# A change to a kernel

A Trainium2 kernel in Tile. Each change is traced through the code before it is run; then its result is given, and at the end why.

## The inputs

From the reference program:

~~~python
D_MODEL = 1024
BATCH = 1
SEQ = 1024
DEPTH = 1
DEC_BATCH = 1
DEC_SEQ = 64
PAST_LEN = 1024
CHUNK = 64
Q_BLOCK = 128
HEAD_DIM = 64
DIFF_HEADS = 4
SB_HEADS = 8
DIFF_WIDTH = DIFF_HEADS * 2 * HEAD_DIM
SB_WIDTH = SB_HEADS * HEAD_DIM
MIX_WIDTH = DIFF_WIDTH + SB_WIDTH
IN_WIDTH = 3 * MIX_WIDTH
D_FF = 4 * D_MODEL
EPS = 1e-6
NEG = -1e30
kernel_name = 'hymba_diff_stickbreaking_streaming_step'
_drawn_inputs = setup_inputs
def setup_inputs(seed: int = 0) -> dict:
    key = jax.random.key(seed)
    ks = jax.random.split(key, 24)
    f32 = jnp.float32
    nrm = lambda k, shape, s: jax.random.normal(k, shape, f32) * s
    gain = lambda k, shape: 1.0 + 0.1 * jax.random.normal(k, shape, f32)
    return {
        'x_prompt': nrm(ks[0], (BATCH, SEQ, D_MODEL), 1.0),
        'x_sample': nrm(ks[1], (DEC_BATCH, DEC_SEQ, D_MODEL), 1.0),
        'c_prompt': nrm(ks[2], (BATCH, D_MODEL), 1.0),
        'c_sample': nrm(ks[3], (DEC_BATCH, D_MODEL), 1.0),
        'cache_diff_k': nrm(ks[4], (DEPTH, DEC_BATCH, PAST_LEN, DIFF_HEADS, 2 * HEAD_DIM), 1.0),
        'cache_diff_v': nrm(ks[5], (DEPTH, DEC_BATCH, PAST_LEN, DIFF_HEADS, 2 * HEAD_DIM), 1.0),
        'cache_sb_k': nrm(ks[6], (DEPTH, DEC_BATCH, PAST_LEN, SB_HEADS, HEAD_DIM), 1.0),
        'cache_sb_v': nrm(ks[7], (DEPTH, DEC_BATCH, PAST_LEN, SB_HEADS, HEAD_DIM), 1.0),
        'w_ada': nrm(ks[8], (DEPTH, D_MODEL, 6 * D_MODEL), 0.2 * D_MODEL ** -0.5),
        'b_ada': nrm(ks[9], (DEPTH, 6 * D_MODEL), 0.02),
        'g_pre_mix': gain(ks[10], (DEPTH, D_MODEL)),
        'g_post_mix': gain(ks[11], (DEPTH, D_MODEL)),
        'w_in': nrm(ks[12], (DEPTH, D_MODEL, IN_WIDTH), D_MODEL ** -0.5),
        'lambda_q1': nrm(ks[13], (DEPTH, HEAD_DIM), 0.1),
        'lambda_k1': nrm(ks[14], (DEPTH, HEAD_DIM), 0.1),
        'lambda_q2': nrm(ks[15], (DEPTH, HEAD_DIM), 0.1),
        'lambda_k2': nrm(ks[16], (DEPTH, HEAD_DIM), 0.1),
        'diff_subln_g': gain(ks[17], (DEPTH, 2 * HEAD_DIM)),
        'w_out': nrm(ks[18], (DEPTH, MIX_WIDTH, D_MODEL), MIX_WIDTH ** -0.5),
        'g_pre_ffn': gain(ks[19], (DEPTH, D_MODEL)),
        'g_post_ffn': gain(ks[20], (DEPTH, D_MODEL)),
        'w_up': nrm(ks[21], (DEPTH, D_MODEL, D_FF), D_MODEL ** -0.5),
        'w_down': nrm(ks[22], (DEPTH, D_FF, D_MODEL), D_FF ** -0.5),
    }
def setup_inputs(seed=0):
    import zlib
    import numpy as np
    out = dict(_drawn_inputs(seed))
    spreads = {}
    factors = {'cache_sb_k': 8.0,
     'cache_sb_v': 5.734,
     'g_post_mix': 4.371,
     'lambda_q1': 8.0,
     'lambda_k1': 8.0,
     'lambda_q2': 8.0,
     'lambda_k2': 8.0,
     'diff_subln_g': 5.767,
     'g_pre_ffn': 3.845,
     'g_post_ffn': 4.733}
    for name, (base, spread) in spreads.items():
        noise = np.random.default_rng([zlib.crc32(name.encode()), seed]).standard_normal(out[name].shape)
        drawn = base * np.exp(spread * noise) if base else spread * noise
        out[name] = __import__('jax').numpy.asarray(drawn.astype(out[name].dtype))
    for name, factor in factors.items():
        out[name] = (out[name] * factor).astype(out[name].dtype)
    return out
~~~

## The kernel

This version passes the check below. Parts that the changes do not touch are left out, as marked.

~~~python
from contextlib import ExitStack
from itertools import chain
import numpy as np
import concourse.bass as bass
import concourse.tile as tile
from concourse import mybir
from concourse.masks import make_identity
F32 = mybir.dt.float32
F32R = mybir.dt.float32r
BF16 = mybir.dt.bfloat16
AF = mybir.ActivationFunctionType
ALU = mybir.AluOpType
P = 128
D = 1024
KT = D // P
TP = 1024
TS = 64
PAST = 1024
DFF = 4096
EPS = 1e-6
LAM_INIT = 0.2
BIG = 1e30
GRP = ((0, 384), (384, 384), (768, 320))
NTT = 9
def fr(ap):
    return ap.bitcast(F32)
def build(tc, I, O):
    nc = tc.nc
    ctx = ExitStack()
    sb = ctx.enter_context(tc.tile_pool(name="sb", bufs=1))
    pp = ctx.enter_context(tc.tile_pool(name="pp", bufs=2, space=bass.MemoryType.PSUM))
    dr = ctx.enter_context(tc.tile_pool(name="dr", bufs=1, space=bass.MemoryType.DRAM))
    at = tc.tile_pool(name="at", bufs=1)
    atp = at.__enter__()
    BUFS = dict(h=6, w=6, raw=3, qk=10, v=2, s=11)
    def big(name, tag, shape, dt=F32R):
        return sb.tile(shape, dt, tag=tag, name=name, bufs=BUFS[tag])
    def small(shape, name, tag, dt=F32, bufs=2):
        return sb.tile(shape, dt, tag=tag, name=name, bufs=bufs)
    def brief(shape, name, tag, dt=F32, bufs=2):
        return atp.tile(shape, dt, tag=tag, name=name, bufs=bufs)
    def bank(name, tag):
        return pp.tile([P, 512], F32, tag=tag, name=name)
    load = nc.sync.dma_start
    mm = nc.tensor.matmul
    def split(src, hi, lo, eh=None, el=None):
        (eh or nc.scalar.copy)(hi, src)
        (el or nc.vector).tensor_tensor(lo, src, fr(hi), ALU.subtract)
    def halves(name, n=2):
        return [big(f"{name}_{i}", "s", [P, 512], F32) for i in range(n)]
    ident = sb.tile([P, P], F32, name="ident")
    make_identity(nc, ident)
    mhalf = sb.tile([P, 1], F32, name="mhalf")
# ... lines 54 to 56 left out
    def rstd(ss, rows, name, add=EPS, inv=1.0 / D):
        r = small([P, 1], name, "rs", bufs=4)
        nc.gpsimd.tensor_scalar(r[:rows], ss, inv, add, ALU.mult, ALU.add)
        nc.gpsimd.tensor_tensor(r[:rows], r[:rows], mhalf[:rows], ALU.pow)
        return r
    def sumsq(srcs, rows, name, scratch):
        ss = small([P, 2], name, "ss", bufs=4)
        for i, (a, jk) in enumerate(zip(srcs, scratch)):
            nc.scalar.activation(jk[:rows, : a.shape[-1]], a, AF.Square, accum_out=ss[:rows, i : i + 1])
        if len(srcs) == 2:
            nc.gpsimd.tensor_tensor(ss[:rows, 0:1], ss[:rows, 0:1], ss[:rows, 1:2], ALU.add)
        return ss[:rows, 0:1]
    x_p = I["x_prompt"].rearrange("b t d -> (b t) d")
    x_s = I["x_sample"].rearrange("b t d -> (b t) d")
    def x_rows(m):
        return (x_p[m * P : (m + 1) * P, :], P) if m < 8 else (x_s, TS)
    def load_halves(tiles, src, rows):
        for i, t in enumerate(tiles):
            load(t[:rows], src[:, 512 * i : 512 * i + 512])
    def group_tiles(name):
        return [[big(f"{name}{c}{g}", "h", [P, KT, 384]) for c in "hl"] for g in range(3)]
    def load_x(m):
        src, rows = x_rows(m)
        if m < 3:
            xs = halves(f"x{m}")
            load_halves(xs, src, rows)
        else:
            x = big(f"x{m}", "qk" if m < 8 else "v", [P, 1024], F32)
            load(x[:rows], src)
            xs = [x[:, :512], x[:, 512:]]
        return xs
    xn = [load_x(m) for m in range(3)]
    cs = brief([65, P], "cs", "mx", bufs=1)
    colT = sb.tile([P, 24], F32, name="colT")
    colE = brief([P, 24], "colE", "ms", bufs=1)
    for r0, a in (
        (49, I["c_prompt"]), (57, I["c_sample"]), (24, I["g_pre_mix"]), (0, I["g_pre_ffn"]),
        (32, I["b_ada"][:, : 2 * D]), (8, I["b_ada"][:, 3 * D : 5 * D]), (48, I["diff_subln_g"]),
    ):
        load(cs[r0 : r0 + a.shape[1] // P], a.rearrange("o (k p) -> (o k) p", p=P))
    sel = sb.tile([5, 2], F32, name="sel")
    load(sel, I["sel"])
    def norm_rows(xs, rows, name):
        xn = halves("xn" + name)
        r = rstd(sumsq([x[:rows] for x in xs], rows, "ss" + name, xn), rows, "rs" + name)
        for x, y in zip(xs, xn):
            nc.scalar.activation(y[:rows], x[:rows], AF.Copy, scale=r[:rows])
        return xn
    def norm_inplace(xs, m):
        rows = x_rows(m)[1]
        jk = [small([P, 512], f"jk{m}{i}", "ah") for i in range(2)]
        r = rstd(sumsq([x[:rows] for x in xs], rows, f"ssa{m}", jk), rows, f"rsa{m}")
        for x in xs:
            nc.vector.tensor_scalar(x[:rows], x[:rows], r[:rows], None, ALU.mult)
    def rows_T(x, rows, name, tag="tr"):
        ps = bank(f"pt{name}", tag)
        for i in range(4):
            nc.tensor.transpose(ps[:, i * P : i * P + rows], x[:rows, i * P : (i + 1) * P], ident[:rows, :rows])
        return ps.rearrange("p (k c) -> p k c", k=4)[:, :, :rows]
    ps = bank("pcol", "pj")
    nc.tensor.transpose(ps[:, :65], cs, ident[:65, :65])
    cv = ps[:, 49:65].rearrange("p (j k) -> p k j", j=2)
    sc = sb.tile([P, KT, 2], F32, name="sc")
    nc.scalar.activation(sc, cv, AF.Sigmoid)
    nc.vector.tensor_tensor(sc, sc, cv, ALU.mult)
    nc.vector.tensor_copy(colT, ps[:, :24])
    nc.vector.tensor_copy(colE, ps[:, 24:48])
    gsub = sb.tile([P, 1], F32, name="gsub")
    nc.vector.tensor_scalar(gsub, ps[:, 48:49], 1.0 - LAM_INIT, None, ALU.mult)
    sc4 = sb.tile([P, KT, 4], F32R, name="sc4")
    nc.scalar.copy(sc4[:, :, 0:2], sc)
    nc.vector.tensor_tensor(sc4[:, :, 2:4], sc, fr(sc4[:, :, 0:2]), ALU.subtract)
    gD = dr.tile([2, 4, 5, 256], F32, name="gD")
    w_ada = I["w_ada"][0].rearrange("(k p) n -> p k n", p=P)
    def ada_rows(c0, n, name, early=False, late=(), exact=()):
        ps = bank("pa" + name, "pj")
        w = 1024 // n
        for q in range(KT // w):
            raw = big(f"ar{name}{q}", "qk" if early else "raw", [P, w, n], F32)
            load(raw, w_ada[:, w * q : w * q + w, c0 : c0 + n])
            if q not in exact:
                hi, lo = big(f"ah{name}{q}", "w", [P, w, n]), big(f"al{name}{q}", "w", [P, w, n])
                split(raw, hi, lo, el=nc.vector if early or q else nc.gpsimd)
            if q == 1 and late:
                late.pop()()
            for i in range(w):
                k = w * q + i
                if q in exact:
                    mm(ps[0:2, :n], lhsT=sc[:, k, :], rhs=raw[:, i, :], start=(k == 0), stop=(k == 7))
                else:
                    mm(ps[0:4, :n], lhsT=sc4[:, k, :], rhs=hi[:, i, :], start=(k == 0), stop=False)
                    mm(ps[0:4, :n], lhsT=sc4[:, k, :], rhs=lo[:, i, :], start=False, stop=(k == 7))
                yield n / (600 if q in exact else 1200)
        return ps
    def modulation(first, n, cols, name, early=False):
        A = sb.tile([P, KT, 2], F32, name="A" + name)
        B = sb.tile([P, KT, 2], F32, name="B" + name)
        w = n // P
        late = []
        def columns(ps, q, part, c0, nm):
            R = big("R" + nm, "s", [P, 512], F32) if early else brief([5, 256], "R" + nm, "R", bufs=1)
            nc.vector.tensor_copy(R[0:4, :n], ps[0:4, :n])
            ps = bank("pc" + nm, "pj")
            for i in range(w):
                mm(ps[:, 2 * i : 2 * i + 2], lhsT=R[0:4, i * P : (i + 1) * P], rhs=sel[0:4, 0:2], start=True, stop=True)
            col = lambda c: cols[:, c : c + w].unsqueeze(2).broadcast_to([P, w, 2])
            o = (B, A)[part][:, w * q : w * q + w, :]
            nc.vector.tensor_tensor(o, ps[:, 0 : 2 * w].rearrange("p (k j) -> p k j", j=2), col(8 + (c0 - first) // P), ALU.add)
            if part:
                nc.vector.scalar_tensor_tensor(o, o, 1.0, col(w * q), ALU.add, ALU.mult)
        def gen():
            for q in range(D // n):
                for part in range(2):
                    nm = f"{name}{q}{part}"
                    c0 = first + D * part + n * q
                    ps = yield from ada_rows(c0, n, nm, early, late, (3,) if early else ())
                    late.append(lambda a=(ps, q, part, c0, nm): columns(*a))
                    if not early:
                        late.pop()()
                        yield None
            if late:
                late.pop()()
        return A, B, gen()
    def gate_rows(first, name, slot, exact=()):
        for q in range(4):
            c0 = first + 256 * q
            ps = yield from ada_rows(c0, 256, f"{name}{q}", exact=exact)
            n = 2 if exact else 4
            R = brief([5, 256], f"R{name}{q}", "R", bufs=1)
            if exact:
                nc.vector.memset(R, 0.0)
            load(R[4:5, :], I["b_ada"][:, c0 : c0 + 256])
            nc.vector.tensor_copy(R[0:n], ps[0:n, :256])
            load(gD[slot, q], R)
            yield None
    def gate(gpost, name, slot, tag):
        GG = big("G" + name, tag, [P, 2, 1024], F32)
        for j, rows in ((0, P), (1, TS)):
            load(GG[:rows, j], gpost[0].partition_broadcast(rows))
        R = big(f"RG{name}", "raw", [5, 4, 256], F32)
        load(R, gD[slot].rearrange("q r c -> r q c"))
        for half in range(2):
            cols = slice(512 * half, 512 * half + 512)
            for j, rows in ((0, P), (1, TS)):
                ps = bank(f"pg{name}{half}{rows}", "pj")
                mm(ps[:rows, :], lhsT=sel[:, j : j + 1].broadcast_to([5, rows]), rhs=R[:, 2 * half : 2 * half + 2], start=True, stop=True)
                nc.vector.tensor_tensor(GG[:rows, j, cols], ps[:rows, :], GG[:rows, j, cols], ALU.mult)
        return GG
    for m in range(3):
        norm_inplace(xn[m], m)
    xp = [[rows_T(xn[m][half], P, f"a{m}{half}", ("tr", "qk", "pv")[m]) for half in range(2)] for m in range(3)]
    A1, B1, ada1 = modulation(0, 512, colE, "m1", True)
    def split_T(x, half, dst, m, rows, el=None):
        g, off = m // 3, (m % 3) * P
        ks = slice(4 * half, 4 * half + 4)
        hi, lo = (a[:, ks, off : off + rows] for a in dst[g])
        split(x[:, :, :rows], hi, lo, el=el)
        if m == 8:
            nc.vector.tensor_tensor(dst[g][0][:, ks, 320:384], x[:, :, :rows], fr(hi), ALU.subtract)
    def modulated(ps, half, m, A, B, dst, name, el=None):
        rows, j = x_rows(m)[1], int(m == 8)
        xt = (small([P, 512], f"xt{name}{half}", "al") if dst is not hT else big(f"xt{name}{half}", "s", [P, 512], F32)).rearrange("p (k c) -> p k c", k=4)
        for i in range(4):
            k = 4 * half + i
            o, a, b = xt[:, i, :rows], A[:, k, j : j + 1], B[:, k, j : j + 1]
            if i % 2 == 0:
                nc.vector.tensor_scalar(o, ps[:, i], a, b, ALU.mult, ALU.add)
            else:
                nc.scalar.activation(o, ps[:, i], AF.Identity, bias=b, scale=a)
        split_T(xt, half, dst, m, rows, el)
    def modulated_T(xn, m, A, B, dst, name, el=None):
        for half in range(2):
            modulated(rows_T(xn[half], x_rows(m)[1], f"{name}{half}"), half, m, A, B, dst, name, el)
    hT = group_tiles("h1")
    for n, m in ((19, 0), (4, 1), (4, 2)):
        for _ in range(n):
            next(ada1)
        modulated(xp[m][0], 0, m, A1, B1, hT, f"a{m}")
    for _ in ada1:
        pass
    for m in range(3):
        modulated(xp[m][1], 1, m, A1, B1, hT, f"a{m}")
    lam4 = small([P, 4, 64], "lam4", "ah")
    for i, n in enumerate(("lambda_q1", "lambda_k1", "lambda_q2", "lambda_k2")):
        load(lam4[:, i, :], I[n][0].partition_broadcast(P))
    nlam = sb.tile([P, 1], F32, name="nlam")
    lsum = sb.tile([P, 2], F32, name="lsum")
    for i in range(2):
        nc.vector.tensor_tensor(lam4[:, 2 * i, :], lam4[:, 2 * i, :], lam4[:, 2 * i + 1, :], ALU.mult)
        nc.scalar.activation(lam4[:, 2 * i + 1, :], lam4[:, 2 * i, :], AF.Copy, accum_out=lsum[:, i : i + 1])
    nc.scalar.activation(lsum, lsum, AF.Exp)
    nc.vector.tensor_tensor(nlam, lsum[:, 1:2], lsum[:, 0:1], ALU.subtract)
    nc.vector.tensor_scalar(nlam, nlam, -LAM_INIT, None, ALU.add)
    sgn = sb.tile([P, 1], F32, name="sgn")
    nc.vector.memset(sgn, 1.0)
    nc.vector.tensor_copy(sgn[64:128], nlam[64:128])
    w_in = I["w_in"][0].rearrange("(k p) n -> p k n", p=P)
    mixD = dr.tile([KT, P, TP + TS], F32, name="mixD")
    xD = dr.tile([NTT, P, D], F32, name="xD")
    smD = dr.tile([8, P, 2, TS], F32, name="smD")
    smV = dr.tile([8, TS, P], F32, name="smV")
    bd = atp.tile([P, 2, P], F32R, name="bd")
    for i in range(2):
        nc.scalar.copy(bd[:, i, :], zero)
    def weights(src, shape, name, tags=("w", "w"), el=None):
        raw = big(name + "r", "raw", shape, F32)
        hi, lo = big(name + "h", tags[0], shape), big(name + "l", tags[1], shape)
        load(raw, src)
        split(raw, hi, lo, el=el or nc.gpsimd)
        return hi, lo
    def dense_T(ps, w, act, g, per=1):
        n = GRP[g][1]
        (wh, wl), (hh, hl) = w, act[g]
        for k in range(KT):
            mm(ps[:, :n], lhsT=wh[:, k, :], rhs=hh[:, k, :n], start=(k == 0), stop=False)
            mm(ps[:, :n], lhsT=wh[:, k, :], rhs=hl[:, k, :n], start=False, stop=False)
            mm(ps[:, :n], lhsT=wl[:, k, :], rhs=hh[:, k, :n], start=False, stop=(k == 7))
            yield 3 * n / 2400
    def unit_cols(u):
        return (u * P, 512 + u * P, 1024 + u * P) if u < 4 else tuple(1536 + 512 * i + (u - 4) * P for i in range(3))
    def family(u):
        return (0, u * P) if u < 4 else (1, (u - 4) * P)
    kout, vout = (
        [O[f"{f}_{c}_{w}"].rearrange("l b t h d -> (l b t) (h d)") for w in ("prompt", "sample") for f in ("diff", "sb")]
        for c in "kv"
    )
    def natural(f, u, g, out, name):
        fam, uc = family(u)
        c0, n = GRP[g]
        nt = 3 if g < 2 else 2
        pt = bank("pn" + name, "pv")
        for i in range(nt):
            nc.tensor.transpose(pt[:, i * P : (i + 1) * P], f[:, i * P : (i + 1) * P], ident)
        if g == 2:
            nc.tensor.transpose(pt[:TS, 256:384], f[:, 256:320], ident)
        o = brief([P, 3, P], "o" + name, "vf", bufs=1)
        ptv = pt[:, :384].rearrange("p (t c) -> p t c", t=3)
        nc.vector.tensor_copy(o[:, :nt], ptv[:, :nt])
        load(out[fam][c0 : c0 + nt * P, uc : uc + P].rearrange("(t p) c -> p t c", p=P), o[:, :nt])
        if g == 2:
            nc.vector.tensor_copy(o[:TS, 2], ptv[:TS, 2])
            load(out[2 + fam][:, uc : uc + P], o[:TS, 2])
        return ptv, o
    U = [dict() for _ in range(8)]
    def proj_weights(u, i):
        c = unit_cols(u)[i]
        return weights(w_in[:, :, c : c + P], [P, KT, P], f"w{'qkv'[i]}{u}", el=nc.vector if u == 0 else None)
    def proj_q(u, g, wq):
        c0, n = GRP[g]
        qs = -0.125 if u < 4 else 0.125
        if g == 0:
            U[u]["Q"] = [big(f"Q{u}{m}", "qk", [P, TP]) for m in range(2)]
        Q = U[u]["Q"]
        ps = bank(f"pq{u}{g}", "pj")
        yield from dense_T(ps, wq, hT, g)
        w = min(n, TP - c0)
        for m in range(2):
            r, o = slice(64 * m, 64 * m + 64), slice(64 - 64 * m, 128 - 64 * m)
            nc.scalar.mul(Q[m][r, c0 : c0 + w], ps[r, :w], qs)
            nc.vector.scalar_tensor_tensor(Q[m][o, c0 : c0 + w], ps[r, :w], qs, fr(Q[m][r, c0 : c0 + w]), ALU.mult, ALU.subtract)
        if g == 2:
            qsm = brief([P, TS], f"qsm{u}", "ms", bufs=1)
            nc.scalar.mul(qsm, ps[:, 256:320], qs)
            load(smD[u, :, 0, :], qsm)
    def proj_k(u, g, wk):
        c0, n = GRP[g]
        if g == 0:
            U[u]["Kd"] = [big(f"K{u}{m}", "qk", [P, TP]) for m in range(2)]
            U[u]["Kl"] = big(f"Kl{u}", "qk", [P, TP])
        Kd, Kl = U[u]["Kd"], U[u]["Kl"]
        ps = bank(f"pk{u}{g}", "pj")
        yield from dense_T(ps, wk, hT, g)
        w = min(n, TP - c0)
        cols = slice(c0, c0 + w)
        kf = small([P, 384], f"kf{u}{g}", "kf", bufs=2)
        nc.scalar.copy(kf[:, :n], ps[:, :n])
        for m in range(2):
            r, o = slice(64 * m, 64 * m + 64), slice(64 - 64 * m, 128 - 64 * m)
            nc.scalar.copy(Kd[m][r, cols], ps[r, :w])
            nc.scalar.copy(Kd[m][o, cols], ps[r, :w])
            nc.vector.tensor_tensor(Kl[r, cols], ps[r, :w], fr(Kd[m][r, cols]), ALU.subtract)
        if g == 2:
            load(smD[u, :, 1, :], kf[:, 256:320])
        natural(kf, u, g, kout, f"k{u}{g}")
        yield 0.33
    def proj_v(u, g, wv):
        c0, n = GRP[g]
        if g == 0:
            U[u]["V"] = big(f"V{u}", "v", [P, 8, 2, P])
        V = U[u]["V"]
        ps = bank(f"pv{u}{g}", "pj")
        yield from dense_T(ps, wv, hT, g)
        vf = small([P, 384], f"vf{u}{g}", "kf", bufs=2)
        nc.scalar.copy(vf[:, :n], ps[:, :n])
        ptv, o = natural(vf, u, g, vout, f"v{u}{g}")
        if g == 2:
            load(smV[u], o[:TS, 2])
        ms = slice(3 * g, min(3 * g + 3, 8))
        src = ptv[:, : ms.stop - ms.start]
        if u < 4:
            h_, l_ = V[:, ms, 0, :], V[:, ms, 1, :]
        else:
            q4 = V.rearrange("p m a (b d) -> p m (a b) d", b=2)
            h_, l_ = q4[:, ms, 0::3, :], q4[:, ms, 1:3, :]
            src = src.rearrange("p t (a d) -> p t a d", a=2)
        split(src, h_, l_)
        yield 0.33
    PW = {}
    def proj(u, g):
        for i, f in enumerate((proj_q, proj_k, proj_v)):
            if g == 0 and (u, i) not in PW:
                PW[u, i] = proj_weights(u, i)
            for n, c in enumerate(f(u, g, PW[u, i])):
                yield c
                m = 3 * g + 3 + i
                if u == 0 and g < 2 and n in (0, 4):
                    if n == 0:
                        norm_inplace(xn[m], m)
                    else:
                        modulated_T(xn[m], m, A1, B1, hT, f"a{m}", nc.gpsimd)
                    yield 0.4
    def qk(u, m, t, c0, w, name):
        S = U[u]
        ps = bank(name, "qk")
        r, qt = slice(64 * m, 64 * m + 64), slice(P * t, P * t + P)
        mm(ps[:, :w], lhsT=S["Q"][m][:, qt], rhs=S["Kd"][m][:, c0 : c0 + w], start=True, stop=False)
        mm(ps[:, :w], lhsT=S["Q"][m][r, qt], rhs=S["Kl"][r, c0 : c0 + w], start=False, stop=True)
        return ps[:, :w]
    def chunks(W):
        return [(c, min(512, W - c)) for c in range(0, W, 512)]
    def transposed(srcs, name, kr=P):
        pt = bank("pt" + name, "tr")
        for i, a in enumerate(srcs):
            nc.tensor.transpose(pt[:kr, i * P : (i + 1) * P], a, ident)
        n = len(srcs) * P
        ah, al = (small([P, 512], f"{x}{name}", x, F32R, bufs=2) for x in ("ah", "al"))
        split(pt[:kr, :n], ah[:kr, :n], al[:kr, :n])
        return ah, al
    def apply_rows(po, parts, values):
        n = sum(len(p[0]) for p in parts)
        done = 0
        pend = []
        def times(ah, al, blocks, kr):
            nonlocal done
            for i in range(len(blocks)):
                v = values(done)
                mm(po[:, 0:256], lhsT=ah[:kr, i * P : (i + 1) * P], rhs=v.rearrange("p a d -> p (a d)"), start=(done == 0), stop=False, skip_group_check=True)
                mm(po[:, 0:P], lhsT=al[:kr, i * P : (i + 1) * P], rhs=v[:, 0, :], start=False, stop=(done == n - 1), skip_group_check=True)
                done += 1
        for blocks, kr, name, pre in parts:
# ... lines 407 to 410 left out
            if len(pend) == 2:
                times(*pend.pop(0))
                yield 0.8
        yield 0.1
        while pend:
            times(*pend.pop(0))
            yield 0.8
    tables = {}
    def exp_rows(e, mn, l, name):
        for i, a in enumerate(e):
            nc.scalar.activation(a, a, AF.Exp, bias=mn, scale=-1.0, accum_out=l[:, i : i + 1])
        for i in range(1, len(e)):
            nc.vector.tensor_tensor(l[:, 0:1], l[:, 0:1], l[:, i : i + 1], ALU.add)
    def to_mix(u, od, rows, c0, mx, dst, name):
        pt = bank(f"pm{name}", "pv")
        nc.tensor.transpose(pt[:, :rows], od[:rows], ident[:rows, :rows])
        nc.scalar.activation(mx, pt[:, :rows], AF.Copy, scale=gsub)
    mixes = {}
    class Diff:
        def __init__(self, u, t):
            self.u, self.t, self.name = u, t, f"{u}_{t}"
            self.cost = 0.33 * (t + 1) + 0.8 * (1 + t // 4) + 0.1
        def score(self):
            u, t = self.u, self.t
            if t == 0:
                tables[u] = big(f"T{u}", "raw", [P, 1024], F32)
                load(tables[u], I["dist"][u])
            T = tables[u]
            ch = chunks(P * (t + 1))
            self.e, self.l = [], []
            for m in range(2):
                s = halves(f"s{self.name}{m}", len(ch))
                e = [a[:, :w] for a, (_, w) in zip(s, ch)]
                mn = brief([P, 2], f"mn{self.name}{m}", "mn", bufs=4)
                for c, (c0, w) in enumerate(ch):
                    ps = qk(u, m, t, c0, w, f"pz{self.name}{m}{c}")
                    o = 896 - P * t + c0
                    nc.vector.tensor_tensor_reduce(
# ... lines 449 to 459 left out
        def apply(self):
            u, t = self.u, self.t
            V = U[u]["V"]
            self.po = po = bank(f"po{self.name}", "pv")
            parts = []
            for c, (c0, w) in enumerate(chunks(P * (t + 1))):
                e0, e1 = self.e[0][c], self.e[1][c]
                def pre(e0=e0, e1=e1):
                    nc.vector.scalar_tensor_tensor(e0, e1, self.cf, e0, ALU.mult, ALU.add)
                parts.append(([e0[:, i : i + P] for i in range(0, w, P)], P, f"{self.name}{c}", pre))
            yield from apply_rows(po, parts, lambda j: V[:, j])
            le = brief([P, 1], f"le{self.name}", "le", bufs=1)
            nc.gpsimd.tensor_scalar(le, self.l[0], self.l[0], EPS, ALU.mult, ALU.mult)
            od = brief([P, P], f"od{self.name}", "od", bufs=1)
            o1 = brief([P, P], f"o1{self.name}", "o1", bufs=1)
            nc.scalar.copy(o1, po[:, P:256])
            nc.vector.tensor_tensor(od, po[:, 0:P], o1, ALU.add)
            r = rstd(sumsq([od], P, f"ssd{self.name}", [o1]), P, f"rsd{self.name}", add=le, inv=1.0 / P)
            nc.gpsimd.tensor_scalar(od, od, r, None, ALU.mult)
            self.od = od
        def finish(self):
            u, t = self.u, self.t
            if t % 2 == 0:
                mixes[u] = brief([P, 256], f"mx{self.name}", "mx", bufs=1)
            mx = mixes[u]
            to_mix(u, self.od, P, t * P, mx[:, (t % 2) * P : (t % 2 + 1) * P], None, self.name)
            if t % 2 == 1:
                load(mixD[u, :, (t - 1) * P : (t + 1) * P], mx)
    def stick(s, kp):
        n = len(s)
        for c in reversed(range(n)):
            w = s[c].shape[-1]
            k = kp[c][:, (1 if c == 0 else 0) : w][:, ::-1]
            nc.vector.tensor_tensor_scan(k, k, k, 1.0 if c == n - 1 else kp[c + 1][:, 0:1], ALU.mult, ALU.bypass)
            nc.vector.tensor_tensor(s[c][:, : w - 1], s[c][:, : w - 1], kp[c][:, 1:w], ALU.mult)
            if c < n - 1:
                nc.gpsimd.tensor_tensor(s[c][:, w - 1 : w], s[c][:, w - 1 : w], kp[c + 1][:, 0:1], ALU.mult)
    def earlier(s, kp, n):
        for a, f in ((s, 0.0), (kp, 1.0)):
            nc.gpsimd.affine_select(a, a, pattern=[[-1, n]], compare_op=ALU.is_gt, fill=f, base=0, channel_multiplier=1)
    class Stick:
        def __init__(self, u, q, hd):
            self.u, self.q, self.hd, self.name = u, q, hd, f"{u}_{q}{hd}"
            self.cost = 0.22 * (4 * q + 3) + 0.43 * (q + 1) + 0.1
# ... lines 504 to 517 left out
        def apply(self):
            u, q, hd = self.u, self.q, self.hd
            r, o = slice(64 * hd, 64 * hd + 64), slice(64 - 64 * hd, 128 - 64 * hd)
            V = U[u]["V"]
            po = bank(f"po{self.name}", "pv")
            pend = []
            def times(jp, ah, al):
                for i in range(2):
                    j = 2 * jp + i
                    v = V[:, j, hd, :]
                    lone = j == 2 * q + 1
                    out = po[:, P:256] if lone else po[:, 0:256]
                    cc = slice(256, 384) if lone else slice(256 * i, 256 * i + 256)
                    mm(out, lhsT=v, rhs=ah[:, cc], start=(j == 0), stop=False, skip_group_check=True)
                    mm(out, lhsT=v, rhs=al[:, cc], start=False, stop=lone, skip_group_check=True)
# ... lines 533 to 552 left out
        def finish(self):
            pass
    ck = [I[n].rearrange("l b (t p) h d -> p (l b t) (h d)", p=P) for n in ("cache_diff_k", "cache_sb_k")]
    cvv = [I[n].rearrange("l b (t p) h d -> p (l b t) (h d)", p=P) for n in ("cache_diff_v", "cache_sb_v")]
    SCH = ((0, 512), (512, 512), (1024, 64))
    class Sample:
        def __init__(self, u):
            self.u, self.name, self.cost = u, f"S{u}", 6.3
        def cache(self):
# ... lines 562 to 579 left out
            Kn = brief([P, 2, TS], f"Kn{u}", "Kn", F32R, bufs=1)
            split(kn[:, 1, :], Kn[:, 0, :], Kn[:, 1, :])
            for m in range(2):
                r = slice(64 * m, 64 * m + 64)
                split(kn[r, 0, :], bd[r, 0, r], bd[r, 1, r])
            self.keys = [(kh[:, 0:512], kl[:, 0:512]), (kh[:, 512:], kl[:, 512:]), (Kn[:, 0, :], Kn[:, 1, :])]
            Vn = brief([TS, 2, P], f"Vn{u}", "Vn", F32R, bufs=1)
            split(vn, Vn[:, 0, :], Vn[:, 1, :])
            V = []
            for i in range(2):
                v = big(f"cv{u}{i}", "qk", [P, 4, 2, P])
                split(vr[:, 4 * i : 4 * i + 4], v[:, :, 0, :], v[:, :, 1, :], el=nc.gpsimd)
                V.append(v)
            self.V = lambda j: V[j // 4][:, j % 4] if j < 8 else Vn
        def products(self, c):
            w = SCH[c][1]
            ps = bank(f"pz{self.name}{c}", "qk")
            h_, l_ = self.keys[c]
            mm(ps[:, :w], lhsT=bd[:, 0, :], rhs=h_, start=True, stop=False)
            mm(ps[:, :w], lhsT=bd[:, 0, :], rhs=l_, start=False, stop=False)
            mm(ps[:, :w], lhsT=bd[:, 1, :], rhs=h_, start=False, stop=True)
            return ps[:, :w]
        def row(self, n):
            return halves(f"{n}{self.u}") + [brief([P, TS], f"{n}t{self.u}", "stl", bufs=2)]
        def score(self):
            u = self.u
            yield from self.cache()
            if u < 4:
                T = self.row("Ts")
# ... lines 609 to 634 left out
        def apply(self):
            u, s = self.u, self.s
            po = bank(f"po{self.name}", "pv")
            parts = [([s[c][:, i * P : (i + 1) * P] for i in range(4)], P, f"{self.name}{c}", None) for c in range(2)]
            yield from apply_rows(po, parts + [([s[2]], TS, f"{self.name}2", None)], self.V)
            o2 = brief([P, 256], f"so2{u}", "so2", bufs=1)
            od = brief([P, P], f"sod{u}", "od", bufs=1)
            if u < 4:
# ... lines 643 to 647 left out
                r = rstd(sumsq([od[:TS]], TS, f"sss{u}", [o3]), TS, f"srs{u}", inv=1.0 / P)
                nc.gpsimd.tensor_scalar(od[:TS], od[:TS], r[:TS], None, ALU.mult)
            else:
                nc.scalar.copy(o2, po[:, 0:256])
# ... lines 652 to 655 left out
        def finish(self):
            u = self.u
            ms = brief([P, TS], f"ms{u}", "ms", bufs=1)
            if u < 4:
                to_mix(u, self.od, TS, TP, ms, None, self.name)
            else:
                pt = bank(f"pm{self.name}", "tr")
                nc.tensor.transpose(pt[:64, :P], self.od[:, 0:64], ident)
                nc.scalar.copy(ms[0:64], pt[0:64, 0:64])
                nc.scalar.copy(ms[64:128], pt[0:64, 64:128])
            load(mixD[u, :, TP:], ms)
    def drain(gen):
        for _ in gen:
            pass
    class Filler:
        def __init__(self):
            self.todo, self.debt = [], 0.0
        def add(self, gen, cost, name=None):
            self.todo.append([gen, cost, name])
        def left(self):
            return sum(x[1] for x in self.todo)
        def spend(self, c):
            self.debt += c
            while self.debt > 0 and self.todo:
                x = next(self.todo[0][0], None)
                if x is None:
                    self.todo.pop(0)
                else:
                    self.todo[0][1] -= x
                    self.debt -= x
            if not self.todo:
                self.debt = 0.0
        def cost_to(self, name):
            c = 0.0
            for x in self.todo:
                c += x[1]
                if x[2] == name:
                    return c
            return 0.0
        def until(self, name):
            while any(x[2] == name for x in self.todo):
                drain(self.todo.pop(0)[0])
                self.debt = 0.0
    def merge(a, b):
        a, b = iter(a), iter(b)
        while True:
            x, y = next(a, None), next(b, None)
            if x is None and y is None:
                return
            yield (x or 0.0) + (y or 0.0)
    A2, B2, mod2 = modulation(3 * D, 256, colT, "m2")
    for i in range(3):
        PW[0, i] = proj_weights(0, i)
    xn += [load_x(m) for m in range(3, NTT)]
    fill = Filler()
    sections = []
    for u in range(4):
        sections.append([Diff(u, t) for t in range(8)])
    for u in range(4, 8):
        sections.append([Stick(u, q, hd) for q in range(4) for hd in range(2)])
    for u in range(7):
        if u != 3:
            sections[u + 1].insert(1, Sample(u))
    sections[3].append(Sample(3))
    sections[7].insert(8, Sample(7))
    steps = [st for sec in sections for st in sec]
    need = []
    for u in range(8):
# ... lines 724 to 730 left out
    def some(rows, n):
        for c in rows:
            if c is None:
                n -= 1
                if n == 0:
                    return
            else:
                yield c
# ... lines 739 to 746 left out
    prev = None
    for j, st in enumerate(steps):
        nxt = steps[j + 1] if j + 1 < len(steps) else None
        for i, mark in need:
            if i == j + 1:
                fill.until(mark)
        ratio = max([fill.cost_to(mark) / sum(cost[j : i - 1]) for i, mark in need if i > j + 1 and sum(cost[j : i - 1]) > 0] + [0.0])
        for c in merge(st.apply(), nxt.score() if nxt is not None else ()):
            fill.spend(c * ratio)
# ... lines 756 to 765 left out
    w_out = I["w_out"][0].rearrange("(k p) n -> p k n", p=P)
    for k in range(KT):
        wo.append(weights(w_out[:, k, :], [P, 1024], f"wo{k}", ("w", "w") if k < 3 else ("qk", "qk"), el=nc.vector))
    mT = group_tiles("m")
    for g, (c0, n) in enumerate(GRP):
        hi, lo = mT[g]
        for k in range(KT):
            st = big(f"mst{g}{k}", "s", [P, 512], F32)
            load(st[:, :n], mixD[k, :, c0 : c0 + n])
            split(st[:, :n], hi[:, k, :n], lo[:, k, :n])
            if g == 2:
                nc.vector.tensor_tensor(hi[:, k, 320:384], st[:, 256:320], fr(hi[:, k, 256:320]), ALU.subtract)
    GG1 = gate(I["g_post_mix"], "g1", 0, "v")
    h2 = [None] * 3
    pend = []
    def tail_T(m, xn):
        g = m // 3
        if h2[g] is None:
            h2[g] = [big(f"h2{c}{g}", "h", [P, KT, 384]) for c in "hl"]
        modulated_T(xn, m, A2, B2, h2, f"b{m}")
    for m in range(NTT):
        g, off = m // 3, (m % 3) * P
        hi, lo = mT[g]
        src, rows = x_rows(m)
        x = halves(f"xr{m}")
        load_halves(x, src, rows)
        pss = []
        for i in range(2):
            ps = bank(f"py{m}{i}", "qk" if i else "pv")
            cols = slice(512 * i, 512 * i + 512)
            for k in range(KT):
                wh, wl = wo[k]
                mm(ps, lhsT=hi[:, k, off : off + P], rhs=wh[:, cols], start=(k == 0), stop=False)
                mm(ps, lhsT=hi[:, k, off : off + P], rhs=wl[:, cols], start=False, stop=(m == 8 and k == 7))
                if m < 8:
                    mm(ps, lhsT=lo[:, k, off : off + P], rhs=wh[:, cols], start=False, stop=(k == 7))
            pss.append(ps)
        if pend:
            tail_T(*pend.pop())
        if m == 8:
            ysm = halves("ysm")
# ... lines 807 to 810 left out
        xn = halves(f"xn{m}")
        jk = [small([P, 512], f"jk{m}{i}", "ah") for i in range(2)]
        for i in range(2):
            nc.vector.tensor_tensor(xn[i][:rows], pss[i][:rows], GG1[:rows, int(m == 8), 512 * i : 512 * i + 512], ALU.mult)
# ... lines 815 to 825 left out
    ffp = ctx.enter_context(tc.tile_pool(name="ff", bufs=1))
    acc = [big(f"acc{m}", "qk", [P, 1024], F32) for m in range(NTT)]
    NB = DFF // 256
    def up_tiles(b):
        hid = []
        for g in range(3):
            if g == 2:
                a = big(f"r{b}{g}", "v", [P, 2, 2, 384])
                rh, rl = [a[:, 0, 0], a[:, 0, 1]], [a[:, 1, 0], a[:, 1, 1]]
            else:
                rh = [big(f"rh{b}{g}{i}", "s", [P, 384]) for i in range(2)]
                if g == 0:
                    rl = [big(f"rl{b}{g}{i}", "s", [P, 384]) for i in range(2)]
# ... lines 839 to 842 left out
    def split_weights(src, shape, name, pool, tag, bufs, el):
        raw = big(name + "r", "raw", shape, F32)
        hi, lo = (pool.tile(shape, F32R, tag=tag, name=name + x, bufs=bufs) for x in "hl")
        load(raw, src)
        split(raw, hi, lo, el=el)
        return hi, lo
    def up_weights(b, i):
        pool, tag, bufs = (sb, "w", BUFS["w"]) if i else (ffp, "w2", 2)
        return split_weights(w_up[:, :, (2 * b + i) * P : (2 * b + i + 1) * P], [P, KT, P], f"wu{b}{i}", pool, tag, bufs, nc.vector)
    def down_weights(b, i, spare=False):
        pool, tag, bufs = (ffp, "w2", 2) if spare else (sb, "w", BUFS["w"])
        return split_weights(w_dn[:, 2 * b + i, :], [P, 1024], f"wd{b}{i}", pool, tag, bufs, nc.vector if i else nc.gpsimd)
    def up(b, i, g, wu, hid):
        n = GRP[g][1]
        rh, rl = hid[g]
        ps = bank(f"pu{b}{g}{i}", "pj")
        drain(dense_T(ps, wu, h2, g))
        sq = small([P, 384], f"sq{b}{g}{i}", "kf")
        nc.scalar.activation(sq[:, :n], ps[:, :n], AF.Relu)
        nc.vector.tensor_tensor(sq[:, :n], sq[:, :n], sq[:, :n], ALU.mult)
        split(sq[:, :n], rh[i][:, :n], rl[i][:, :n])
        if g == 2:
            nc.vector.tensor_tensor(rh[i][:, 320:384], sq[:, 256:320], fr(rh[i][:, 256:320]), ALU.subtract)
# ... lines 866 to 891 left out
        def half(i, ps):
            a = acc[m][:, 512 * i : 512 * i + 512]
            if m == 8:
                nc.scalar.copy(ps[:TS], a[64:128])
                nc.vector.tensor_tensor(a[:TS], a[:TS], ps[:TS], ALU.add)
            nc.scalar.activation(ps[:rows], a[:rows], AF.Square, accum_out=ss[:rows, i : i + 1])
            cols = slice(512 * i, 512 * i + 512)
            nc.vector.tensor_tensor(y[:rows, cols], a[:rows], G[:rows, cols], ALU.mult)
        down(b, m, blocks, half)
        def finish():
            nc.gpsimd.tensor_tensor(ss[:rows, 0:1], ss[:rows, 0:1], ss[:rows, 1:2], ALU.add)
            r = rstd(ss[:rows, 0:1], rows, f"rsf{m}")
            out = y_p[m * P : (m + 1) * P, :] if m < 8 else y_s
            for i in range(2):
                cols = slice(512 * i, 512 * i + 512)
                nc.vector.scalar_tensor_tensor(y[:rows, cols], y[:rows, cols], r[:rows], x[:rows, cols], ALU.mult, ALU.add)
                load(out[:, cols], y[:rows, cols])
# ... lines 909 to 938 left out
_INS = [
# ... lines 940 to 943 left out
_OUTS = [
# ... lines 945 to 963 left out
def kernel(**inputs):
# ... lines 965 to 967 left out
    arrays, I, O = {}, {}, {}
    given = {n: np.ascontiguousarray(inputs[n]) for n in _INS}
    given.update(constants())
    for name, a in given.items():
        arrays[f"in_{name}"] = a
        I[name] = nc.dram_tensor(f"in_{name}", a.shape, mybir.dt.from_np(a.dtype), kind="ExternalInput").ap()
    for name, shape in _OUTS:
        O[name] = nc.dram_tensor(f"out_{name}", shape, F32, kind="ExternalOutput").ap()
# ... lines 976 to 980 left out
~~~

## The check

Each version is built for the chip and then run in the instruction-level simulator with its race detector on. The run must end, and the outputs must be finite and agree with the reference within bounds. A version can fail by a data race, a semaphore race, a deadlock, NaN or inf, wrong values, a read of memory that it has not written, or a refusal by the build. The simulator fills memory that was never written with NaN and refuses most reads of bytes that still belong to an earlier tile. Tile gives a tile its slot at its first write; tiles of one tag take their slots in the order in which the code first writes them, while other ready work may be reordered; a deadlock over slots is found when the kernel is built.

## Change 1, to the kernel above

~~~diff
--- before.py
+++ after.py
@@ -86,6 +86,10 @@
             xs = [x[:, :512], x[:, 512:]]
         return xs
     xn = [load_x(m) for m in range(3)]
+    w_ada = I["w_ada"][0].rearrange("(k p) n -> p k n", p=P)
+    ahead = [big(f"ar0{q}", "qk", [P, 2, 512], F32) for q in range(1)]
+    for q in range(1):
+        load(ahead[q], w_ada[:, 2 * q : 2 * q + 2, 0:512])
     cs = brief([65, P], "cs", "mx", bufs=1)
     colT = sb.tile([P, 24], F32, name="colT")
     colE = brief([P, 24], "colE", "ms", bufs=1)
@@ -127,15 +131,17 @@
     nc.scalar.copy(sc4[:, :, 0:2], sc)
     nc.vector.tensor_tensor(sc4[:, :, 2:4], sc, fr(sc4[:, :, 0:2]), ALU.subtract)
     gD = dr.tile([2, 4, 5, 256], F32, name="gD")
-    w_ada = I["w_ada"][0].rearrange("(k p) n -> p k n", p=P)
     def ada_rows(c0, n, name, early=False, late=(), exact=()):
         ps = bank("pa" + name, "pj")
         w = 1024 // n
         for q in range(KT // w):
-            raw = big(f"ar{name}{q}", "qk" if early else "raw", [P, w, n], F32)
-            load(raw, w_ada[:, w * q : w * q + w, c0 : c0 + n])
+            if early and ahead:
+                raw = ahead.pop(0)
+            else:
+                raw = big(f"ar{name}{q}", "qk" if early else "raw", [P, w, n], F32)
+                load(raw, w_ada[:, w * q : w * q + w, c0 : c0 + n])
             if q not in exact:
-                hi, lo = big(f"ah{name}{q}", "w", [P, w, n]), big(f"al{name}{q}", "w", [P, w, n])
+                hi, lo = big(f"ah{name}{q}", "v" if early else "w", [P, w, n]), big(f"al{name}{q}", "raw" if early else "w", [P, w, n])
                 split(raw, hi, lo, el=nc.vector if early or q else nc.gpsimd)
             if q == 1 and late:
                 late.pop()()
@@ -169,7 +175,7 @@
                 for part in range(2):
                     nm = f"{name}{q}{part}"
                     c0 = first + D * part + n * q
-                    ps = yield from ada_rows(c0, n, nm, early, late, (3,) if early else ())
+                    ps = yield from ada_rows(c0, n, nm, early, late, (1,3,) if early else ())
                     late.append(lambda a=(ps, q, part, c0, nm): columns(*a))
                     if not early:
                         late.pop()()
@@ -228,12 +234,42 @@
         for half in range(2):
             modulated(rows_T(xn[half], x_rows(m)[1], f"{name}{half}"), half, m, A, B, dst, name, el)
     hT = group_tiles("h1")
-    for n, m in ((19, 0), (4, 1), (4, 2)):
+    w_in = I["w_in"][0].rearrange("(k p) n -> p k n", p=P)
+    def weights(src, shape, name, tags=("w", "w"), el=None, early="raw"):
+        raw = big(name + "r", early, shape, F32)
+        hi, lo = big(name + "h", tags[0], shape), big(name + "l", tags[1], shape)
+        load(raw, src)
+        split(raw, hi, lo, el=el or nc.gpsimd)
+        return hi, lo
+    def dense_T(ps, w, act, g, ks=range(KT)):
+        n = GRP[g][1]
+        (wh, wl), (hh, hl) = w, act[g]
+        for k in ks:
+            mm(ps[:, :n], lhsT=wh[:, k, :], rhs=hh[:, k, :n], start=(k == 0), stop=False)
+            mm(ps[:, :n], lhsT=wh[:, k, :], rhs=hl[:, k, :n], start=False, stop=False)
+            mm(ps[:, :n], lhsT=wl[:, k, :], rhs=hh[:, k, :n], start=False, stop=(k == 7))
+            yield 3 * n / 2400
+    def unit_cols(u):
+        return (u * P, 512 + u * P, 1024 + u * P) if u < 4 else tuple(1536 + 512 * i + (u - 4) * P for i in range(3))
+    def proj_weights(u, i):
+        c = unit_cols(u)[i]
+        return weights(w_in[:, :, c : c + P], [P, KT, P], f"w{'qkv'[i]}{u}", el=nc.gpsimd if u == 0 else None, early="qk" if u == 0 else "raw")
+    PW = {}
+    for _ in range(16):
+        next(ada1)
+    for i in range(3):
+        PW[0, i] = proj_weights(0, i)
+    for n, m in ((3, 0), (4, 1), (4, 2)):
         for _ in range(n):
             next(ada1)
         modulated(xp[m][0], 0, m, A1, B1, hT, f"a{m}")
     for _ in ada1:
         pass
+    PS = {}
+    for i, tag in enumerate(("tr", "qk", "pv")):
+        PS[i] = bank(f"p0{i}", tag)
+        for _ in dense_T(PS[i], PW[0, i], hT, 0, range(4)):
+            pass
     for m in range(3):
         modulated(xp[m][1], 1, m, A1, B1, hT, f"a{m}")
     lam4 = small([P, 4, 64], "lam4", "ah")
@@ -250,7 +286,6 @@
     sgn = sb.tile([P, 1], F32, name="sgn")
     nc.vector.memset(sgn, 1.0)
     nc.vector.tensor_copy(sgn[64:128], nlam[64:128])
-    w_in = I["w_in"][0].rearrange("(k p) n -> p k n", p=P)
     mixD = dr.tile([KT, P, TP + TS], F32, name="mixD")
     xD = dr.tile([NTT, P, D], F32, name="xD")
     smD = dr.tile([8, P, 2, TS], F32, name="smD")
@@ -258,22 +293,6 @@
     bd = atp.tile([P, 2, P], F32R, name="bd")
     for i in range(2):
         nc.scalar.copy(bd[:, i, :], zero)
-    def weights(src, shape, name, tags=("w", "w"), el=None):
-        raw = big(name + "r", "raw", shape, F32)
-        hi, lo = big(name + "h", tags[0], shape), big(name + "l", tags[1], shape)
-        load(raw, src)
-        split(raw, hi, lo, el=el or nc.gpsimd)
-        return hi, lo
-    def dense_T(ps, w, act, g, per=1):
-        n = GRP[g][1]
-        (wh, wl), (hh, hl) = w, act[g]
-        for k in range(KT):
-            mm(ps[:, :n], lhsT=wh[:, k, :], rhs=hh[:, k, :n], start=(k == 0), stop=False)
-            mm(ps[:, :n], lhsT=wh[:, k, :], rhs=hl[:, k, :n], start=False, stop=False)
-            mm(ps[:, :n], lhsT=wl[:, k, :], rhs=hh[:, k, :n], start=False, stop=(k == 7))
-            yield 3 * n / 2400
-    def unit_cols(u):
-        return (u * P, 512 + u * P, 1024 + u * P) if u < 4 else tuple(1536 + 512 * i + (u - 4) * P for i in range(3))
     def family(u):
         return (0, u * P) if u < 4 else (1, (u - 4) * P)
     kout, vout = (
@@ -298,17 +317,14 @@
             load(out[2 + fam][:, uc : uc + P], o[:TS, 2])
         return ptv, o
     U = [dict() for _ in range(8)]
-    def proj_weights(u, i):
-        c = unit_cols(u)[i]
-        return weights(w_in[:, :, c : c + P], [P, KT, P], f"w{'qkv'[i]}{u}", el=nc.vector if u == 0 else None)
     def proj_q(u, g, wq):
         c0, n = GRP[g]
         qs = -0.125 if u < 4 else 0.125
         if g == 0:
             U[u]["Q"] = [big(f"Q{u}{m}", "qk", [P, TP]) for m in range(2)]
         Q = U[u]["Q"]
-        ps = bank(f"pq{u}{g}", "pj")
-        yield from dense_T(ps, wq, hT, g)
+        ps, ks = (PS[0], range(4, KT)) if u + g == 0 else (bank(f"pq{u}{g}", "pj"), range(KT))
+        yield from dense_T(ps, wq, hT, g, ks)
         w = min(n, TP - c0)
         for m in range(2):
             r, o = slice(64 * m, 64 * m + 64), slice(64 - 64 * m, 128 - 64 * m)
@@ -324,8 +340,8 @@
             U[u]["Kd"] = [big(f"K{u}{m}", "qk", [P, TP]) for m in range(2)]
             U[u]["Kl"] = big(f"Kl{u}", "qk", [P, TP])
         Kd, Kl = U[u]["Kd"], U[u]["Kl"]
-        ps = bank(f"pk{u}{g}", "pj")
-        yield from dense_T(ps, wk, hT, g)
+        ps, ks = (PS[1], range(4, KT)) if u + g == 0 else (bank(f"pk{u}{g}", "pj"), range(KT))
+        yield from dense_T(ps, wk, hT, g, ks)
         w = min(n, TP - c0)
         cols = slice(c0, c0 + w)
         kf = small([P, 384], f"kf{u}{g}", "kf", bufs=2)
@@ -344,8 +360,8 @@
         if g == 0:
             U[u]["V"] = big(f"V{u}", "v", [P, 8, 2, P])
         V = U[u]["V"]
-        ps = bank(f"pv{u}{g}", "pj")
-        yield from dense_T(ps, wv, hT, g)
+        ps, ks = (PS[2], range(4, KT)) if u + g == 0 else (bank(f"pv{u}{g}", "pj"), range(KT))
+        yield from dense_T(ps, wv, hT, g, ks)
         vf = small([P, 384], f"vf{u}{g}", "kf", bufs=2)
         nc.scalar.copy(vf[:, :n], ps[:, :n])
         ptv, o = natural(vf, u, g, vout, f"v{u}{g}")
@@ -361,7 +377,6 @@
             src = src.rearrange("p t (a d) -> p t a d", a=2)
         split(src, h_, l_)
         yield 0.33
-    PW = {}
     def proj(u, g):
         for i, f in enumerate((proj_q, proj_k, proj_v)):
             if g == 0 and (u, i) not in PW:
@@ -369,7 +384,7 @@
             for n, c in enumerate(f(u, g, PW[u, i])):
                 yield c
                 m = 3 * g + 3 + i
-                if u == 0 and g < 2 and n in (0, 4):
+                if u == 0 and g < 2 and n in ((0, 3) if g == 0 else (0, 4)):
                     if n == 0:
                         norm_inplace(xn[m], m)
                     else:
@@ -704,8 +719,6 @@
                 return
             yield (x or 0.0) + (y or 0.0)
     A2, B2, mod2 = modulation(3 * D, 256, colT, "m2")
-    for i in range(3):
-        PW[0, i] = proj_weights(0, i)
     xn += [load_x(m) for m in range(3, NTT)]
     fill = Filler()
     sections = []
~~~

### Trace

1. Hunks in order.
- (a) `w_ada` moves up; `ahead` holds one "qk" tile `ar00` [P,2,512], loaded from `w_ada[:, 0:2, 0:512]`.
- (b) `ada_rows` takes that tile first. Early `hi` moves from tag "w" to "v", early `lo` from "w" to "raw".
- (c) Early `exact` becomes `(1,3,)`.
- (d) `w_in`, `weights`, `dense_T`, `unit_cols`, `proj_weights` and `PW` move up. `weights` gains `early`, `dense_T` trades `per` for `ks`.
- (e) Unit 0 weights are made after 16 steps of `ada1`, with raws in "qk".
- (f) `PS[0..2]`, PSUM tags "tr", "qk", "pv", get k = 0..3 of group 0 before the second-half `modulated` calls.
- (g) `proj_q`, `proj_k`, `proj_v` continue with `range(4, KT)` when `u + g == 0`.
- (h) `proj` uses trip numbers (0, 3) for g = 0. The old `PW` loop is removed.

2. Hunk (a): is the popped tile the right data? The first call is `modulation(0, 512, ...)`, q = 0, part 0, so `c0 = 0`, n = 512, w = 2. The replaced load was `w_ada[:, 0:2, 0:512]`, identical to the early one. After one pop `ahead` is empty, and q = 1 goes to the `else` branch. `mod2` and `gate_rows` have early False, so the list cannot leak there. The name `ar00` collides with nothing like `arm1000`.

3. Hunk (b), sizes. `hi` and `lo` are 1024 four-byte words, 4 KiB. Tag "v" already holds [P,8,2,P], 8 KiB; "raw" already holds [P,8,128], 4 KiB. No tag grows and none is new, so SBUF space is unchanged.

4. Hunk (b), slots. Non-exact trips are q = 0 and 2 in four calls, so 8 `hi` tiles pass through 2 "v" slots and 8 `lo` tiles through 3 "raw" slots. Each is last read by its own matmuls, which precede the next trip's in code. The third `hi` waits for the first trip's matmuls, which wait for nothing later. Next on "v" are x8 and `V0`; next on "raw" are later weight raws, tables or the ada tiles of `mod2`. All follow the end of `ada1` in code. No cycle.

5. Hunk (c): does an exact trip in the middle break the sum? Trip q = 0 writes `ps[0:4]` with `start=(k == 0)` over all 512 columns. Trip q = 1 writes `ps[0:2]` with `lhsT=sc[:, k, :]`, k = 2, 3, start False. Trip q = 2 returns to rows 0:4, and q = 3 is exact with stop at k = 7. Rows 0:2 gather high part plus exact terms; rows 2:4 the low-part terms for k = 0, 1, 4, 5. `columns` copies `ps[0:4]` and adds the pairs with `sel`. The full product for k = 2, 3 therefore sits in rows 0:2 with nothing owed in rows 2:4. On PSUM bits, the Trainium skill's PSUM page says a first matmul clears the bank for its quadrant and later ones without the flag add where the bit is set. Only one start occurs, at k = 0, and it sets bits on every column.

6. Operands of the exact trip: `sc` is F32 [P,KT,2], `raw` F32, both in SBUF, output 2×512 in one bank. `sc` is complete before `sc4` is made from it. Legal, and the same form as q = 3.

7. Yield counts. Each call yields 2 × 4 = 8 in either branch. 16 steps finish calls 1 and 2 of the loop `q`/`part`. Then 3 more steps reach the third yield of call 3, where `q == 1 and late` runs the columns of call 2. The sum is 16 + 3 = 19, the old count, so A and B for k = 0..3 exist before the first `modulated`. The pop is outside `if q not in exact`, so making q = 1 exact does not skip it. `late` holds one item at each pop.

8. Hunk (e), "qk" slots: are ten enough? After 16 steps, 8 ada raws have been created; three PW raws make 11. The eleventh waits on ada raw 1, read by its split. The remaining 8 ada raws, then x3..x7, then `Q` (2), `Kd` (2) and `Kl` (1) follow. PW raws are read only by their splits. x3..x7 plus five projection tiles are 10 tiles in all, exactly 10 slots. None of the PW raws lasts into that set, since their splits need only "w" slots.

9. "w" slots: six tiles for q, k, v, high and low, against 6 slots that early ada no longer touches. Could the next "w" writer block something PW needs? PW tiles are read by the projection matmuls for unit 0, which need hT and PSUM, not new "w" tiles. The removed loop created the same six at a later place, so the set held is the same. The gpsimd split reads SBUF `raw` and SBUF `hi`; no PSUM operand reaches that engine.

10. Hunk (f): who writes what `dense_T(PS[i], PW[0, i], hT, 0, range(4))` reads? It reads hT[0] at k = 0..3, columns 0..383. `modulated(xp[m][0], 0, m, ...)` writes ks 0:4, columns 0:128, 128:256 and 256:384 for m = 0, 1, 2. All three are in code before. Second-half writes go to ks 4:8, disjoint bytes; if Tile sees a wider overlap it adds an order, never a cycle, because the PS matmuls do not depend on half 1.

11. PSUM slots at that point. `xp[m]` fills both banks of "tr", "qk", "pv"; "pj" belongs to ada. `PS[0]` needs the bank of `xp[0][0]`, whose readers are the already written half-0 `modulated`. The same holds for m = 1, 2. Second halves remain in the other banks and are read next, with no TensorE work required.

12. Is `PS` alive too long? During `proj(0,0)`, `pta30` takes the bank freed by `xp[0][1]`. `pta31` needs either that bank after `modulated` or the bank of `PS[0]`. In the second case the release waits for the `Q` evacuations, written later in code. Do those depend on `pta31`? They need `PS[0]`, finished with k = 7 before the n = 3 yield, and `Q` slots. Neither needs `pta31`, so other ready work can proceed. On "pv", `pnk00` takes the bank of `xp[2][1]`; `pnv00` follows either it or `PS[2]`, which `nc.scalar.copy(vf...)` has read earlier in code. "qk" keeps one free bank beside `PS[1]`.

13. Accumulation across the gap: k = 0 carries start, k = 3 ends with stop False, k = 4..7 continue in the same tile, k = 7 stops. No other tile can sit in that bank while `PS[i]` lives, so no foreign start clears its bits. Each of the three has its own bank, and the TensorE page states that matmuls start and complete in program order.

14. Hunk (h). For g = 0, `proj_q` yields only n = 0..3, so the old n = 4 would never fire for x3. With 3 it fires once for i = 0, 1, 2, giving m = 3, 4, 5. In `proj_k` the extra `yield 0.33` is n = 4 and not matched. For g = 1, eight yields keep n = 4. All hT[1] columns are therefore written before `proj(0,1)`, and m = 6, 7, 8 before `proj(0,2)`.

15. Names: `weights` keeps its positional arguments for the `wo` call; `dense_T` is called with four arguments in `up`; `PW` exists before `proj`. `zero` comes from left-out lines but its use is unmoved. The driver lines around the first `proj(0, 0)` are left out; nothing printed consumes `PS` twice.

16. Weighing. No printed line gives a missing writer, a slot cycle or a wrong sum. The riskiest new access is the split accumulation in `PS[i]` beside the second-half banks. It is closed by `range(4)` matching ks 0:4, and by `range(4, KT)` resuming in the same tile. The forecast is a pass, with the residual risk in bank rotation on "tr".

Verdict before the run: it passes the check (chance of passing: 85 in 100).

### Result

The version passed the check.

## Why change 1 passed

A near version read memory that it had not written, or went out of bounds:

~~~text
RuntimeError: Attempt to read data for psum tensor pam100_185 (id: 8) accessed memory that's partially uninitialized
~~~

From that version to this one (the hunks that bear on the fault; 12 others are left out):

~~~diff
--- before.py
+++ after.py
@@ -176,5 +176,5 @@
                     nm = f"{name}{q}{part}"
                     c0 = first + D * part + n * q
-                    ps = yield from ada_rows(c0, n, nm, early, late, (0,2,) if early else ())
+                    ps = yield from ada_rows(c0, n, nm, early, late, (1,3,) if early else ())
                     late.append(lambda a=(ps, q, part, c0, nm): columns(*a))
                     if not early:
~~~

The easiest place to break is the `ps` bank of `ada_rows`, which receives two heights of matmul: `ps[0:4, :n]` on ordinary trips and `ps[0:2, :n]` on exact trips. Only k = 0 carries a start, so the k = 0 matmul must cover all four rows that later trips add to and that `R[0:4, :n]` copies out. With `(1,3,)`, trip q = 0 is not exact: its start matmul writes rows 0 to 3 across all 512 columns, and the two-row trips q = 1 and q = 3 then only add to rows 0 and 1.

With `(0,2,)`, k = 0 starts rows 0:2 only. At k = 2 the trip q = 1 adds into `ps[0:4, :n]` without a start while rows 2:4 were never written. The message names `pam100_185`, the bank of the first call, and calls it "partially uninitialized", which fits. The reading instruction is not named; likely the k = 2 matmul.

The deciding rule comes from the message and from the Trainium skill's PSUM page. That page says any matmul write sets the bits of its columns for the whole 32-partition quadrant. On a chip, rows 2:4 would therefore add onto stale data (not run). The original kernel was protected by `(3,)`.

The trace in hindsight. The forecast was right. Step 5 decided it: trip q = 0 "writes `ps[0:4]` with `start=(k == 0)` over all 512 columns", which is what `(0,2,)` loses. It did not spell out that this start must cover the tallest later write, and step 16 ranked the `PS[i]` split as riskier. The pass settles, for the simulator, the slot doubts of steps 4, 8 and 9 and the bank rotation on "tr" in step 12. Step 15 set the left-out driver lines aside.

To carry over. When a change moves which trips of a PSUM accumulation write fewer rows, check that the one matmul with the start flag covers every row that later matmuls add to and that the copy reads.
